# A change to a kernel

A Trainium2 kernel in Tile. Each change is traced through the code before it is run; then its result is given, and at the end why.

## The inputs

From the reference program:

~~~python
D_MODEL = 1024
BATCH = 1
SEQ = 256
DEPTH = 2
CTX_LEN = 256
GRID_W = 64
CONV_DIM = 512
CONV_K = 31
NA_HEADS = 8
HEAD_DIM = 64
NA_DIM = NA_HEADS * HEAD_DIM
NA_KH_MAX = 8
NA_KW = 16
ROPE_THETA = 10000.0
FFN_DIM = 2816
FFN_CONV_K = 3
N_BRANCH = 2
EPS = 1e-6
GLU_END = 2 * CONV_DIM
QKV_END = GLU_END + 3 * NA_DIM
IN_DIM = QKV_END + N_BRANCH * D_MODEL
N_MIXERS = 2
SB_HEADS = 16
SB_HEAD_DIM = D_MODEL // SB_HEADS
Q_BLOCK = 128
D_RNN = (D_MODEL * 5) // 4
LRU_BLOCKS = 10
LRU_BLOCK_W = D_RNN // LRU_BLOCKS
CONV_W = 4
LRU_C = 8.0
D_FF = ((8 * D_MODEL // 3 + 127) // 128) * 128
N_SUB = 3
MACARON_W = 0.5
N_SB_LAYERS = (DEPTH + 1) // 2
N_LRU_LAYERS = DEPTH // 2
_drawn_inputs = setup_inputs
def setup_inputs(seed=0):
    out = dict(first_inputs(seed))
    for name, value in second_inputs(seed + 1).items():
        if name != "x":
            out[name + "_2"] = value
    return out
def setup_inputs(seed=0):
    import zlib
    import numpy as np
    out = dict(_drawn_inputs(seed))
    spreads = {}
    factors = {'norm1_g': 8.0,
     'conv_dw_b': 6.096,
     'conv_ln_g': 8.0,
     'conv_ln_b': 8.0,
     'na_rpb': 8.0,
     'norm2_g': 5.443,
     'ffn_dw_b': 4.849,
     'lru_b_r_2': 7.524,
     'lru_b_i_2': 3.331,
     'final_norm_g_2': 2.803}
    for name, (base, spread) in spreads.items():
        noise = np.random.default_rng([zlib.crc32(name.encode()), seed]).standard_normal(out[name].shape)
        drawn = base * np.exp(spread * noise) if base else spread * noise
        out[name] = jnp.asarray(drawn.astype(out[name].dtype))
    for name, factor in factors.items():
        out[name] = (out[name] * factor).astype(out[name].dtype)
    return out
~~~

## The kernel

This version passes the check below. Parts that the changes do not touch are left out, as marked.

~~~python
import math
from contextlib import ExitStack
import numpy as np
import concourse.bass as bass
import concourse.tile as tile
from concourse import mybir
from concourse._compat import with_exitstack
F32 = mybir.dt.float32
F32R = mybir.dt.float32r
AF = mybir.ActivationFunctionType
ALU = mybir.AluOpType
AX = mybir.AxisListType
P = 128
D = 1024
T = 256
KD = 8
FFN = 2816
KF = 22
CK = 31
CPAD = 15
UW = T + 2 * CPAD
RNN = 1280
KR = 10
EPS = 1e-6
NEG = -1.0e30
N_HALVES = 562
FILL_NS = 15000
C_ID, C_ONE, C_R, C_U, C_TRI, C_COS, C_SIN = 0, 128, 256, 384, 512, 640, 896
NC_COLS = 1152
_VEC = [
# ... lines 31 to 38 left out
VO = {}
# ... lines 40 to 43 left out
NV_COLS = _o
class Weights:
    AHEAD_LOAD = 3
    AHEAD_SPLIT = 2
    def __init__(self, nc, pool_raw, pool_hl, dram):
        self.nc, self.pr, self.ph, self.dram = nc, pool_raw, pool_hl, dram
        self.pos = 0
        self.order = []
        self.raw = {}
        self.hl = {}
        self.n_load = 0
        self.n_split = 0
    def load_to(self, i):
        while self.n_load <= min(i, N_HALVES - 1):
            t = self.pr.tile([P, 1024], F32, tag="raw", name="raw")
            self.nc.sync.dma_start(out=t, in_=self.dram[self.n_load])
            self.raw[self.n_load] = t
            self.n_load += 1
    def split_to(self, i):
        while self.n_split <= min(i, N_HALVES - 1):
            self.load_to(self.n_split)
            r = self.raw.pop(self.n_split)
            h = self.ph.tile([P, 1024], F32R, tag="whi", name="whi")
            l = self.ph.tile([P, 1024], F32R, tag="wlo", name="wlo")
            self.nc.scalar.copy(h, r)
            self.nc.vector.tensor_tensor(l, r, h.bitcast(F32), op=ALU.subtract)
            self.hl[self.n_split] = (h, l)
            self.n_split += 1
            self.load_to(self.n_split + self.AHEAD_LOAD - 1)
    def block(self, key, r0, c0, n=1):
        half, o = divmod(self.pos, 8)
        assert o + n <= 8
        self.split_to(half + self.AHEAD_SPLIT)
        if o == 0:
            self.hl.pop(half - 1, None)
        h, l = self.hl[half]
        self.order.append((key, r0, c0, n))
        self.pos += n
        s = slice(o * P, (o + n) * P)
        return h[:, s], l[:, s]
@with_exitstack
def two_block_kernel(ctx: ExitStack, tc: tile.TileContext, order, xT_d, ctxT_d, wst, mv, vec_d, cst_d, rpb_d, wri_d, out_d):
    nc = tc.nc
    V, S, PE, G = nc.vector, nc.scalar, nc.tensor, nc.gpsimd
    one = ctx.enter_context(tc.tile_pool(name="one", bufs=1))
    praw = ctx.enter_context(tc.tile_pool(name="praw", bufs=4))
    phl = ctx.enter_context(tc.tile_pool(name="phl", bufs=3))
    pada = ctx.enter_context(tc.tile_pool(name="pada", bufs=4))
    ptmp = ctx.enter_context(tc.tile_pool(name="ptmp", bufs=8))
    pbig = ctx.enter_context(tc.tile_pool(name="pbig", bufs=2))
    psml = ctx.enter_context(tc.tile_pool(name="psml", bufs=6))
    pslot = ctx.enter_context(tc.tile_pool(name="pslot", bufs=1))
    pps = ctx.enter_context(tc.tile_pool(name="pps", bufs=5, space=bass.MemoryType.PSUM))
    cst = one.tile([P, NC_COLS], F32, name="cst")
    vec = one.tile([P, NV_COLS], F32, name="vec")
    xT = one.tile([P, KD, 2 * T], F32, name="xT")
    h_hi = one.tile([P, KD, 2 * T], F32R, name="h_hi")
    h_lo = one.tile([P, KD, 2 * T], F32R, name="h_lo")
    ssq = one.tile([P, 2 * T], F32, name="ssq")
    rstd = one.tile([P, 2 * T], F32, name="rstd")
    csil = one.tile([P, 24], F32, name="csil")
    crep = one.tile([P, 2, KD, 2, 16], F32, name="crep")
    mod = one.tile([P, 30 + 12, KD], F32, name="mod")
    eps_c = one.tile([P, 1], F32, name="eps_c")
    am = one.tile([P, 16, KD], F32, name="am")
    ident, ones = cst[:, C_ID:C_ID + P], cst[:, C_ONE:C_ONE + P]
    rmat, umat = cst[:, C_R:C_R + P], cst[:, C_U:C_U + P]
    cos_t, sin_t = cst[:, C_COS:C_COS + T], cst[:, C_SIN:C_SIN + T]
    def vcol(name, i, n=1):
        return vec[:, VO[name] + i:VO[name] + i + n]
    class Slots:
        def __init__(self, first, w, dt=F32):
            self.first, self.w, self.dt, self.t = first, w, dt, {}
        def __getitem__(self, i):
            per = 512 // self.w
            s = i // per
            if self.first + s >= 24:
                if not self.t:
                    self.t[0] = wide()
                return self.t[0][:, i * self.w:i * self.w + self.w]
            if s not in self.t:
                n = f"s{self.first + s}"
                self.t[s] = pslot.tile([P, 512], self.dt, tag=n, name=n)
            o = i % per * self.w
            return self.t[s][:, o:o + self.w]
    def wide():
        return pslot.tile([P, 2288], F32, tag="wide", name="wide")
    def tmp(w=512, dt=F32):
        return ptmp.tile([P, 512], dt, tag="tmp", name="tmp")[:, :w]
    def psum():
        return pps.tile([P, 512], F32, tag="ps", name="ps")
    W = Weights(nc, praw, phl, wst)
    order.append(W)
    mvq = []
    bg = []
    def pump(ns):
        while ns > 0 and bg:
            try:
                ns -= next(bg[0])
            except StopIteration:
                bg.pop(0)
    def finish(g):
        for _ in g:
            pass
        for lst in (bg, mvq):
            if g in lst:
                lst.remove(g)
    ada_loaded = {}
    ada_next = [2 * KD]
    def ada_first():
        for g in range(2):
            for k in range(KD):
                for h in range(2):
                    n = (g * KD + k) * 2 + h
                    if n < 24:
                        t = pslot.tile([P, 512], F32, tag=f"s{n}", name=f"s{n}")
                    elif n < 28:
                        if n == 24:
                            wd = wide()
                        t = wd[:, 512 * (n - 24):512 * (n - 23)]
                    else:
                        t = tmp()
                    nc.sync.dma_start(out=t, in_=mv[g, k, :, 512 * h:512 * h + 512])
                    ada_loaded[g * KD + k, h] = t
    def ada_load(n):
        while ada_next[0] < min(n, 30 * KD):
            g, k = divmod(ada_next[0], KD)
            t = pada.tile([P, 1024], F32, tag="ada", name="ada")
            nc.sync.dma_start(out=t, in_=mv[g, k])
            for h in range(2):
                ada_loaded[ada_next[0], h] = t[:, 512 * h:512 * h + 512]
            ada_next[0] += 1
    def matvec(g, cset, jobs):
        q = pps.tile([P, 512], F32, tag="mv", name="mv", bufs=2)
# ... lines 178 to 193 left out
        rows = pada.tile([P, 512], F32, tag="rows", name="rows", bufs=1)
        S.copy(rows, q)
        fin.append((g, rows, jobs))
    def finalize():
        g, rows, jobs = fin.pop(0)
        q = psum()
        for j in range(4):
            PE.transpose(q[:, j * P:j * P + P], rows[:, j * P:j * P + P], ident)
        qv = q.rearrange("p (j h e x) -> p h e j x", j=4, h=2, e=2)
        for v, slot, bcol in jobs:
            m = mod[:, slot, :].rearrange("p (h j) -> p h j", h=2)
            b = vec[:, bcol:bcol + KD].rearrange("p (h j) -> p h j", h=2)
            V.tensor_tensor(m, qv[:, :, 0, :, 16 * v], b, op=ALU.add)
            V.tensor_tensor(m, qv[:, :, 1, :, 16 * v], m, op=ALU.add)
    fin = []
    mv_tasks = {}
    for l in range(2):
        for j in range(6):
            jobs = [(0, l * 6 + j, VO["b_ada"] + 48 * l + 8 * j)]
            if l == 0 or j < 2:
                jobs.append((1, 30 + (j if l == 0 else 6 + j), VO["b_ada"] + 48 * l + 8 * j))
            mv_tasks[l * 6 + j] = matvec(l * 6 + j, 0, jobs)
    for l in range(2):
# ... lines 217 to 219 left out
    def fill(steps):
        while steps > 0 and mvq:
            try:
                if next(mvq[0]):
                    steps -= 1
            except StopIteration:
                mvq.pop(0)
    hooks = []
    since = [0]
    def tick(pe_ns):
        if fin:
            finalize()
        if hooks:
            try:
                next(hooks[0])
            except StopIteration:
                hooks.pop(0)
        since[0] += pe_ns
        if since[0] > FILL_NS:
            since[0] -= FILL_NS
            fill(1)
    def drain_hooks():
        while hooks:
            tick(0)
    def need(*slots):
        for s in slots:
            finish(mv_tasks[s])
            while any(f[0] <= s for f in fin):
                finalize()
    def ss_add(k, t0, t1):
        x = xT[:, k, t0:t1]
        if k == 0:
            S.activation(ssq[:, t0:t1], x, AF.Square)
        else:
            q = tmp(t1 - t0)
            S.activation(q, x, AF.Square)
            V.tensor_tensor(ssq[:, t0:t1], ssq[:, t0:t1], q, op=ALU.add)
    def rsqrt(y, q, n, width):
        S.activation(y, q, AF.Abs_reciprocal_sqrt, scale=1.0 / width, bias=eps_c)
        v, t = tmp(n), tmp(n)
        V.tensor_scalar(v, q, -0.5 / width, -0.5 * EPS, op0=ALU.mult, op1=ALU.add)
        V.tensor_tensor(t, y, y, op=ALU.mult)
        V.tensor_tensor(t, t, v, op=ALU.mult)
        V.scalar_tensor_tensor(y, t, 1.5, y, op0=ALU.add, op1=ALU.mult)
    def rstd_of(t0, t1, steps=3):
        n = t1 - t0
        fill(1)
        q = psum()
        PE.matmul(q[:, :n], lhsT=ones, rhs=ssq[:, t0:t1], start=True, stop=True)
        fill(steps - 1)
        rsqrt(rstd[:, t0:t1], q[:, :n], n, D)
    lazy = []
    def norm_split(segs):
        def one_tile(k):
            for t0, t1, a, sh in segs:
                hp = tmp(t1 - t0)
                V.scalar_tensor_tensor(
                    hp, xT[:, k, t0:t1], a[:, k:k + 1], rstd[:, t0:t1], op0=ALU.mult, op1=ALU.mult
                )
                s = sh[:, k:k + 1]
                S.activation(h_hi[:, k, t0:t1], hp, AF.Identity, bias=s)
                V.scalar_tensor_tensor(
                    h_lo[:, k, t0:t1], hp, s, h_hi[:, k, t0:t1].bitcast(F32), op0=ALU.add, op1=ALU.subtract
                )
        assert not lazy
        lazy.extend((one_tile, k) for k in range(KD))
    def scaled(slot, sc, g):
        a = am[:, slot]
        V.scalar_tensor_tensor(a, sc, 1.0, g, op0=ALU.add, op1=ALU.mult)
        return a
    def mm3(q, wb, rh, rl, start, stop):
        wh, wl = wb
        PE.matmul(q, lhsT=wh, rhs=rh, start=start, stop=False)
        PE.matmul(q, lhsT=wh, rhs=rl, start=False, stop=False)
        PE.matmul(q, lhsT=wl, rhs=rh, start=False, stop=stop)
    def proj(key, cols, ks, rhs, n, evac, pump_ns, r0=0, group=1):
        i = 0
        while i < len(cols):
            part = cols[i:i + group]
            i += len(part)
            ns = len(part) * len(ks) * 3 * n * 0.425
            qs = [psum() for _ in part]
            for j, k in enumerate(ks):
                for _ in range(2 if j == 0 else 1):
                    if lazy:
                        f, kk = lazy.pop(0)
                        f(kk)
                for q, c in zip(qs, part):
                    rh, rl = rhs(k)
                    mm3(q[:, :n], W.block(key, r0 + k * P, c), rh, rl, j == 0, j == len(ks) - 1)
                if group > 1:
                    pump(pump_ns * group / len(ks))
            if group == 1:
                pump(pump_ns)
            for c, q in zip(part, qs):
                evac(c, q)
            tick(ns)
            group = 1
    def hrhs(t0, t1):
        return lambda k: (h_hi[:, k, t0:t1], h_lo[:, k, t0:t1])
    def split_out(hi, lo, src):
        S.copy(hi, src)
        V.tensor_tensor(lo, src, hi.bitcast(F32), op=ALU.subtract)
    def seg_view(ap, ns):
        return ap.rearrange("p (s t) -> p s t", s=ns)
    def mixer1(l, first_group):
        n_tok = 2 * T if l == 0 else T
        ns = n_tok // T
        pz = 2500 if l == 0 else 900
        key = ("w_in", l)
        upad = wide()[:, :4 * ns * UW].rearrange("p (i s t) -> p i s t", s=ns, t=UW)
        cacc = Slots(0, n_tok)
        qT, kT, vt = Slots(4, 512), Slots(8, 512), Slots(12, 512)
        a_hi, a_lo = Slots(16, n_tok, F32R), Slots(20, n_tok, F32R)
        c_hi, c_lo = Slots(12, n_tok, F32R), Slots(0, n_tok, F32R)
        m_st, m_lo, m_hi = Slots(4, n_tok), Slots(4 if l == 0 else 8, n_tok, F32R), Slots(16, n_tok, F32R)
        for z in (slice(0, CPAD), slice(CPAD + T, UW)):
            V.memset(upad[:, :, :, z], 0.0)
        pend = {}
        def glu_evac(c, q):
            if c < 512:
                pend[c] = q
                return
            sg = tmp(n_tok)
            S.activation(sg, q[:, :n_tok], AF.Sigmoid)
            i = (c - 512) // P
            V.tensor_tensor(
                upad[:, i, :, CPAD:CPAD + T], seg_view(pend.pop(c - 512)[:, :n_tok], ns), seg_view(sg, ns), op=ALU.mult
            )
        def conv_task():
            for i in range(4):
                acc = seg_view(cacc[i], ns)
                for t in range(CK):
                    w = vcol("conv_dw", (l * CK + t) * 4 + i)
                    src = upad[:, i, :, t:t + T]
                    if t == 0:
                        S.activation(acc, src, AF.Identity, scale=w, bias=vcol("conv_dw_b", l * 4 + i))
                    else:
                        V.scalar_tensor_tensor(acc, src, w, acc, op0=ALU.mult, op1=ALU.add)
                        yield n_tok * 1.04 + 130
        cols = [c for i in range(4) for c in (P * i, 512 + P * i)]
        proj(key, cols, range(KD), hrhs(0, n_tok), n_tok, glu_evac, 0, group=4 if first_group else 1)
        conv = conv_task()
        bg.insert(0, conv)
        def rope(dst):
            yield
            rp = psum()
            PE.matmul(rp[:, :T], lhsT=rmat, rhs=dst, start=True, stop=True)
            t1 = tmp(T)
            V.tensor_tensor(t1, rp[:, :T], sin_t, op=ALU.mult)
            t2 = tmp(T)
            V.tensor_tensor(t2, dst, cos_t, op=ALU.mult)
            V.tensor_tensor(dst, t1, t2, op=ALU.add)
        def q_evac(c, q):
            i = (c - 1024) // P
            S.activation(qT[i][:, :n_tok], q[:, :n_tok], AF.Copy, scale=0.125)
            hooks.append(rope(qT[i][:, :T]))
        def k_evac(c, q):
            i = (c - 1536) // P
            S.copy(kT[i], q)
            hooks.append(rope(kT[i][:, :T]))
        proj(key, [1024 + P * i for i in range(4)], range(KD), hrhs(0, n_tok), n_tok, q_evac, pz)
        proj(key, [1536 + P * i for i in range(4)], range(KD), hrhs(0, 2 * T), 2 * T, k_evac, pz)
        def v_half(half):
            qs = [psum() for _ in range(4)]
            for k in range(KD):
                wh, wl = W.block(key, k * P, 2048 + 256 * half, 2)
                for c in range(4):
                    tk = slice(P * c, P * c + P)
                    PE.matmul(qs[c][:, :T], lhsT=h_hi[:, k, tk], rhs=wh, start=k == 0, stop=False)
                    PE.matmul(qs[c][:, :T], lhsT=h_lo[:, k, tk], rhs=wh, start=False, stop=False)
                    PE.matmul(qs[c][:, :T], lhsT=h_hi[:, k, tk], rhs=wl, start=False, stop=k == KD - 1)
                pump(pz * 0.5)
                if k % 2:
                    tick(2600)
            for c in range(4):
                S.copy(vt[c][:, 256 * half:256 * half + 256], qs[c][:, :T])
        units = [(0, i, qc) for i in range(4) for qc in range(2)]
        if l == 0:
            units += [(1, i, qc) for i in range(4) for qc in range(2)]
        probs, pts = {}, {}
        halves = [slice(0, 64), slice(64, P)]
        def stage_a(u):
            kind, i, qc = u
            tq = T * kind + P * qc
            qs = [psum() for _ in range(2)]
            for kc in ((0, 1) if kind == 0 else (1,)):
                o = kc * T if kind == 0 else 0
                for q, hp in zip(qs, halves):
                    PE.matmul(
                        q[:, o:o + T], lhsT=qT[i][hp, tq:tq + P], rhs=kT[i][hp, kc * T:kc * T + T], start=True, stop=True
                    )
            ss = []
            for e, q in enumerate(qs):
                if kind == 0:
                    b = psml.tile([P, T], F32, tag="rpb", name="rpb", bufs=2)
                    nc.sync.dma_start(out=b, in_=rpb_d[l, 2 * i + e, qc])
                    s = tmp()
                    S.copy(s[:, T:], q[:, T:])
                    V.tensor_tensor(s[:, :T], q[:, :T], b, op=ALU.add)
                else:
                    s = q[:, :T]
                ss.append(s)
            mxs = []
            for s in ss:
                mx = psml.tile([P, 1], F32, tag="mx", name="mx")
                V.tensor_reduce(mx, s, axis=AX.X, op=ALU.max, negate=True)
                mxs.append(mx)
            for e, s in enumerate(ss):
                p = s if kind == 0 else tmp(T)
                sm = psml.tile([P, 1], F32, tag="sm", name="sm")
                S.activation(p, s, AF.Exp, bias=mxs[e], accum_out=sm)
                probs[u, e] = p, sm
        def stage_n(u):
            for e in range(2):
                p, sm = probs[u, e]
                rc = psml.tile([P, 1], F32, tag="rc", name="rc")
                V.reciprocal(rc, sm)
                if e == 0:
                    S.activation(p, p, AF.Copy, scale=rc)
                else:
                    V.tensor_scalar(p, p, rc, None, op0=ALU.mult)
        def stage_b(u):
            kind, i, qc = u
            nch = 4 if kind == 0 else 2
            for e in range(2):
                p, _ = probs.pop((u, e))
                q = psum()
                for c in range(nch):
                    PE.transpose(q[:, c * P:c * P + P], p[:, c * P:c * P + P], ident)
                if qc == 0:
                    pts[kind, i, e] = pbig.tile([P, 4, T], F32, tag="pt", name="pt")
                S.copy(
                    pts[kind, i, e][:, :nch, qc * P:qc * P + P], q[:, :nch * P].rearrange("p (c q) -> p c q", q=P)
                )
        def stage_c(u):
            kind, i, qc = u
            if qc == 0:
                return
            pt = [pts.pop((kind, i, e)) for e in range(2)]
            o = pps.tile([P, 512], F32, tag="po", name="po", bufs=1)
            chs = range(4) if kind == 0 else range(2, 4)
            for j, c in enumerate(chs):
                for e in range(2):
                    hd = 2 * i + e
                    PE.matmul(
                        o[halves[e], :T], lhsT=vt[c][:, 64 * hd:64 * hd + 64], rhs=pt[e][:, j, :],
                        start=j == 0, stop=j == len(chs) - 1,
                    )
            ts = slice(T * kind, T * kind + T)
            split_out(a_hi[i][:, ts], a_lo[i][:, ts], o[:, :T])
        def unit_at(n):
            return units[n] if 0 <= n < len(units) else None
        v_half(0)
        drain_hooks()
        stage_a(units[0])
        v_half(1)
        stage_n(units[0])
        for n in range(1, len(units) + 3):
            if unit_at(n - 3):
                stage_c(units[n - 3])
            if unit_at(n - 2):
                stage_b(units[n - 2])
            if unit_at(n):
                stage_a(units[n])
            pump(700)
            if unit_at(n):
                stage_n(units[n])
            tick(3400)
        gt = Slots(12, n_tok)
        def gate_evac(c, q):
            S.activation(gt[((c - 2560) // P) % 4], q[:, :n_tok], AF.Sigmoid)
        def na_evac(c, q):
            j = c // P
            V.tensor_tensor(m_st[j], q[:, :n_tok], gt[j % 4], op=ALU.mult)
# ... lines 495 to 500 left out
            def chan_sum(src):
                t = tmp(n_tok)
                V.tensor_tensor(t, src(0), src(1), op=ALU.add)
                V.tensor_tensor(t, t, src(2), op=ALU.add)
                V.tensor_tensor(t, t, src(3), op=ALU.add)
                return t
# ... lines 507 to 529 left out
        gt = Slots(24, n_tok)
        hooks.append(conv_norm())
        def cv_evac(c, q):
            j = c // P
            t = tmp(n_tok)
            V.tensor_tensor(t, q[:, :n_tok], gt[j % 4], op=ALU.mult)
            t2 = tmp(n_tok)
            V.tensor_tensor(t2, t, m_st[j], op=ALU.add)
            split_out(m_hi[j], m_lo[j], t2)
# ... lines 539 to 548 left out
    def residual(gates):
        def evac(c, q):
            j = c // P
            for t0, t1, g in gates:
                V.scalar_tensor_tensor(
                    xT[:, j, t0:t1], q[:, t0:t1], g[:, j:j + 1], xT[:, j, t0:t1], op0=ALU.mult, op1=ALU.add
                )
            ss_add(j, gates[0][0], gates[-1][1])
        return evac
    def conv_ffn(l):
        n_tok = 2 * T if l == 0 else T
        ns = n_tok // T
        pz = 1500 if l == 0 else 600
        nk = 11 if l == 0 else 22
        u_hi = u_lo = None
        pend = {}
        def up_evac(c, q):
            nonlocal u_hi, u_lo
            i = c // P
            w = [vcol("ffn_dw", (l * 3 + t) * 44 + i) for t in range(3)]
            t = tmp(n_tok)
            S.activation(t, q[:, :n_tok], AF.Identity, scale=w[1], bias=vcol("ffn_dw_b", l * 44 + i))
            tv, qv = seg_view(t, ns), seg_view(q[:, :n_tok], ns)
            V.scalar_tensor_tensor(
                tv[:, :, 1:], qv[:, :, :T - 1], w[0], tv[:, :, 1:], op0=ALU.mult, op1=ALU.add
            )
            V.scalar_tensor_tensor(
                tv[:, :, :T - 1], qv[:, :, 1:], w[2], tv[:, :, :T - 1], op0=ALU.mult, op1=ALU.add
            )
            if i < 22:
                pend[i] = t
                return
            S.activation(t, t, AF.Silu)
            u = tmp(n_tok)
            V.tensor_tensor(u, t, pend.pop(i - 22), op=ALU.mult)
            split_out(u_hi[(i - 22) % nk], u_lo[(i - 22) % nk], u)
        need(l * 6 + 3, l * 6 + 4)
        segs = [(0, T, scaled(2, mod[:, l * 6 + 4], vcol("norm2_g", 8 * l, 8)), mod[:, l * 6 + 3])]
        if l == 0:
            segs.append((T, 2 * T, scaled(3, mod[:, 34], vcol("norm2_g", 0, 8)), mod[:, 33]))
        rstd_of(0, n_tok)
        norm_split(segs)
        need(l * 6 + 5)
        gates = [(0, T, mod[:, l * 6 + 5])]
        if l == 0:
            gates.append((T, 2 * T, mod[:, 35]))
        res = residual(gates)
        for hf in range(22 // nk):
            u_hi, u_lo = Slots(0, n_tok, F32R), Slots(11, n_tok, F32R)
            cols = [c for i in range(nk * hf, nk * hf + nk) for c in (P * i, P * (22 + i))]
            proj(("w_up", l), cols, range(KD), hrhs(0, n_tok), n_tok, up_evac, pz, group=4 if hf == 0 else 1)
            def down_evac(c, q):
                if hf == 22 // nk - 1:
                    return res(c, q)
                j = c // P
                for t0, t1, g in gates:
                    V.scalar_tensor_tensor(
                        xT[:, j, t0:t1], q[:, t0:t1], g[:, j:j + 1], xT[:, j, t0:t1], op0=ALU.mult, op1=ALU.add
                    )
            proj(("w_down", l), [P * j for j in range(KD)], range(nk), lambda k: (u_hi[k], u_lo[k]),
                 n_tok, down_evac, pz, r0=nk * hf * P)
    def sub_mod(l, j, what):
        return mod[:, 12 + 9 * l + 3 * j + what]
    def sub_norm(l, j):
        need(12 + 9 * l + 3 * j, 12 + 9 * l + 3 * j + 1)
        a = scaled(4, sub_mod(l, j, 1), vcol("norm_g_2", (l * 3 + j) * 8, 8))
        rstd_of(0, T)
        norm_split([(0, T, a, sub_mod(l, j, 0))])
    def sub_gate(l, j, half):
        need(12 + 9 * l + 3 * j + 2)
        g = am[:, 5]
        if half:
            V.tensor_scalar(g, sub_mod(l, j, 2), 1.0, 0.5, op0=ALU.add, op1=ALU.mult)
        else:
            V.tensor_scalar(g, sub_mod(l, j, 2), 1.0, None, op0=ALU.add)
        return [(0, T, g)]
    def swiglu(l, j, f):
        u_hi, u_lo = Slots(0, T, F32R), Slots(11, T, F32R)
        pend = {}
        def up_evac(c, q):
            i = c // P
            if i < 22:
                t = tmp(T)
                S.activation(t, q[:, :T], AF.Silu)
                pend[i] = t
                return
            u = tmp(T)
            V.tensor_tensor(u, q[:, :T], pend.pop(i - 22), op=ALU.mult)
            split_out(u_hi[i - 22], u_lo[i - 22], u)
        sub_norm(l, j)
        cols = [c for i in range(22) for c in (P * i, P * (22 + i))]
        proj(("ffn_w_gu_2", l, f), cols, range(KD), hrhs(0, T), T, up_evac, 700, group=4)
        res = residual(sub_gate(l, j, True))
        proj(("ffn_w_down_2", l, f), [P * i for i in range(KD)], range(22), lambda k: (u_hi[k], u_lo[k]),
             T, res, 2500)
    def stick_breaking(l, j):
        qT, kT = Slots(0, T), Slots(4, T)
        vt = Slots(8, 256)
        o_hi, o_lo = Slots(12, T, F32R), Slots(16, T, F32R)
        key = ("sb_w_qkv_2", 0)
        sub_norm(l, j)
        def q_evac(c, q):
            S.activation(qT[c // P], q[:, :T], AF.Copy, scale=0.125)
        def k_evac(c, q):
            S.copy(kT[(c - D) // P], q[:, :T])
        proj(key, [P * i for i in range(KD)], range(KD), hrhs(0, T), T, q_evac, 900, group=4)
        proj(key, [D + P * i for i in range(KD)], range(KD), hrhs(0, T), T, k_evac, 900)
        for part in range(4):
            qs = [psum() for _ in range(2)]
            for k in range(KD):
                wh, wl = W.block(key, k * P, 2048 + 256 * part, 2)
                for c in range(2):
                    tk = slice(P * c, P * c + P)
                    PE.matmul(qs[c][:, :T], lhsT=h_hi[:, k, tk], rhs=wh, start=k == 0, stop=False)
                    PE.matmul(qs[c][:, :T], lhsT=h_lo[:, k, tk], rhs=wh, start=False, stop=False)
                    PE.matmul(qs[c][:, :T], lhsT=h_hi[:, k, tk], rhs=wl, start=False, stop=k == KD - 1)
                pump(200)
            for c in range(2):
                S.copy(vt[4 * c + part], qs[c][:, :T])
        S.preload_act_table_set("natural_log_exp_and_others")
        ws = {}
        wd = wide()
        sps = [wd[:, 768 * e:768 * e + 768] for e in range(2)]
        neg = wd[:, 1536:1536 + P]
        zt = [xT[:, 3 * e:3 * e + 3, T:] for e in range(2)]
        V.tensor_scalar(neg, cst[:, C_TRI:C_TRI + P], -NEG, NEG, op0=ALU.mult, op1=ALU.add)
        dt = [Slots(20, 512), Slots(22, 512)]
        halves = [slice(0, 64), slice(64, P)]
        def stage_a(i):
            qs = [psum() for _ in range(2)]
            for q, hp in zip(qs, halves):
                PE.matmul(q[:, :T], lhsT=kT[i][hp, :P], rhs=qT[i][hp], start=True, stop=True)
            for q, hp in zip(qs, halves):
                PE.matmul(q[:, T:T + P], lhsT=kT[i][hp, P:], rhs=qT[i][hp, P:], start=True, stop=True)
            z = zt[i % 2]
            for e, q in enumerate(qs):
                V.tensor_tensor(z[:, e, :P], q[:, :P], neg, op=ALU.add)
                V.tensor_tensor(z[:, 2, P * e:P * e + P], q[:, T:T + P], neg, op=ALU.add)
                S.copy(z[:, e, P:], q[:, P:T])
            sp = sps[i % 2].rearrange("p (a t) -> p a t", t=T)
            S.activation(sp, z, AF.Abs)
            S.activation(sp, sp, AF.Exp, scale=-1.0)
            S.activation(sp, sp, AF.Ln, bias=1.0)
            V.scalar_tensor_tensor(sp, z, 0.0, sp, op0=ALU.max, op1=ALU.add)
        def heads(ap):
            return ap.rearrange("p (e t) -> p e t", e=2)
        def stage_b(i):
            sp, z = sps[i % 2], zt[i % 2]
            qa, qb = psum(), psum()
            PE.matmul(qa, lhsT=umat, rhs=sp[:, :512], start=True, stop=True)
            PE.matmul(heads(qa)[:, :, P:], lhsT=ones, rhs=sp[:, 512:], start=False, stop=True, skip_group_check=True)
            PE.matmul(qb[:, :T], lhsT=umat, rhs=sp[:, 512:], start=True, stop=True)
            da, db = dt[i % 2][0], dt[i % 2][1][:, :T]
            V.tensor_tensor(heads(da), z[:, :2], heads(qa), op=ALU.subtract)
            V.tensor_tensor(db, z[:, 2], qb[:, :T], op=ALU.subtract)
            S.activation(da, da, AF.Exp)
            S.activation(db, db, AF.Exp)
            ws[i] = da, db
        def stage_c(i):
            o = pps.tile([P, 512], F32, tag="po", name="po", bufs=1)
            da, db = ws.pop(i)
            cs = [slice(64 * ((2 * i + e) % 4), 64 * ((2 * i + e) % 4) + 64) for e in range(2)]
            for e in range(2):
                PE.matmul(o[halves[e], :T], lhsT=vt[i // 2][:, cs[e]], rhs=da[:, T * e:T * e + T], start=True, stop=True)
            for e in range(2):
                PE.matmul(o[halves[e], P:T], lhsT=vt[4 + i // 2][:, cs[e]], rhs=db[:, P * e:P * e + P],
                          start=False, stop=True, skip_group_check=True)
            split_out(o_hi[i], o_lo[i], o[:, :T])
        for n in range(KD + 2):
            if 0 <= n - 2 < KD:
                stage_c(n - 2)
            if 0 <= n - 1 < KD:
                stage_b(n - 1)
            if n < KD:
                stage_a(n)
            tick(3700)
        res = residual(sub_gate(l, j, False))
        proj(("sb_w_o_2", 0), [P * i for i in range(KD)], range(KD), lambda k: (o_hi[k], o_lo[k]),
             T, res, 900, group=4)
    def lambda_rates():
        lam = vcol("lru_lambda", 0, KR)
        sc = [psml.tile([P, KR], F32, tag=f"lam{i}", name=f"lam{i}", bufs=1) for i in range(5)]
        e, t, t2, a, s8 = sc
        V.tensor_scalar(t, lam, -1.0, None, op0=ALU.mult)
        V.tensor_tensor(t2, lam, t, op=ALU.min)
        S.activation(e, t2, AF.Exp)
        V.tensor_scalar(t2, e, 2.0, None, op0=ALU.add)
        V.reciprocal(t2, t2)
        V.tensor_tensor(e, e, t2, op=ALU.mult)
        V.tensor_tensor(t2, e, e, op=ALU.mult)
# ... lines 739 to 742 left out
        V.tensor_tensor(a, a, e, op=ALU.mult)
        V.tensor_scalar(a, a, 2.0, None, op0=ALU.mult)
        V.scalar_tensor_tensor(a, t, 0.0, a, op0=ALU.max, op1=ALU.add)
        V.tensor_scalar(s8, a, -8.0, None, op0=ALU.mult)
        V.tensor_scalar(a, a, 8.0, None, op0=ALU.mult)
        p8 = a
        return s8, p8
    def rglru(l, j):
        xc, rg, ig, gt = Slots(0, T), Slots(5, T), Slots(10, T), Slots(15, T)
# ... lines 752 to 757 left out
        def wri_block(n):
            t = wri[n // 4] if n < 16 else wd
            return t[:, n % 4 * P:n % 4 * P + P]
        y_hi, y_lo = Slots(0, T, F32R), Slots(5, T, F32R)
        key = ("lru_w_in_2", 0)
        sub_norm(l, j)
        for i in range(2):
            V.memset(hxs[i][:, :3], 0.0)
        def xb_evac(c, q):
            i = (c - RNN) // P
            hx = hxs[i % 2]
            V.tensor_copy(hx[:, 3:3 + T], q[:, :T])
            x = xc[i]
            S.activation(x, hx[:, 0:T], AF.Identity, scale=vcol("lru_conv_w", i), bias=vcol("lru_conv_b", i))
            for tap in range(1, 4):
                V.scalar_tensor_tensor(
                    x, hx[:, tap:tap + T], vcol("lru_conv_w", tap * KR + i), x, op0=ALU.mult, op1=ALU.add
                )
            later.append(i)
            if len(later) > 2:
                gates_of(later.pop(0))
        def gates_of(i):
            q = psum()
            PE.matmul(q[:, :T], lhsT=wri_block(i), rhs=xc[i], start=True, stop=True)
            PE.matmul(q[:, T:], lhsT=wri_block(KR + i), rhs=xc[i], start=True, stop=True)
            S.activation(rg[i], q[:, :T], AF.Sigmoid, bias=vcol("lru_b_r", i))
            S.activation(ig[i], q[:, T:], AF.Sigmoid, bias=vcol("lru_b_i", i))
            V.tensor_tensor(ig[i], ig[i], xc[i], op=ALU.mult)
        later = []
        proj(key, [RNN + P * i for i in range(KR)], range(KD), hrhs(0, T), T, xb_evac, 600)
        while later:
            gates_of(later.pop(0))
        def decay(i):
            S.activation(xc[i], rg[i], AF.Exp, scale=s8[:, i:i + 1])
            S.activation(rg[i], rg[i], AF.Tanh, scale=p8[:, i:i + 1])
            t = tmp(T)
            S.activation(t, xc[i], AF.Square)
            V.scalar_tensor_tensor(rg[i], t, 1.0, rg[i], op0=ALU.add, op1=ALU.mult)
        def scan(i):
            S.activation(rg[i], rg[i], AF.Sqrt)
            V.tensor_tensor(ig[i], ig[i], rg[i], op=ALU.mult)
            V.tensor_tensor_scan(ig[i], xc[i], ig[i], initial=0.0, op0=ALU.mult, op1=ALU.add)
        def output(i, src):
            t = tmp(T)
            S.activation(t, src, AF.Gelu_apprx_tanh)
            y = tmp(T)
            V.tensor_tensor(y, t, ig[i], op=ALU.mult)
            split_out(y_hi[i], y_lo[i], y)
        def gate_evac(c, q):
            i = c // P
            if i < 6:
                V.tensor_copy(gt[i], q[:, :T])
            if i < 3:
                for n in range(4 * i, min(KR, 4 * i + 4)):
                    decay(n)
            elif i < 5:
                for n in range(5 * (i - 3), 5 * (i - 2)):
                    scan(n)
            elif i == 5:
                for n in range(6):
                    output(n, gt[n])
            else:
                output(i, q[:, :T])
        proj(key, [P * i for i in range(KR)], range(KD), hrhs(0, T), T, gate_evac, 0)
        res = residual(sub_gate(l, j, False))
        proj(("lru_w_out_2", 0), [P * i for i in range(KD)], range(KR), lambda k: (y_hi[k], y_lo[k]),
             T, res, 900, group=4)
    with tc.manual_schedule():
        nc.sync.dma_start(out=vec, in_=vec_d)
        ada_first()
        nc.scalar.dma_start(out=xT[:, :, :T], in_=xT_d)
        nc.scalar.dma_start(out=xT[:, :, T:], in_=ctxT_d)
        nc.scalar.dma_start(out=cst, in_=cst_d)
        V.memset(eps_c, EPS)
        ada_load(2 * KD + 4)
        W.load_to(W.AHEAD_LOAD - 1)
        S.activation(csil, vec[:, :24], AF.Silu)
        for i, o in ((0, 0), (1, 8)):
            V.tensor_copy(crep[:, 0, :, i, :], csil[:, o:o + KD].unsqueeze(2).to_broadcast([P, KD, 16]))
# ... lines 837 to 840 left out
        for l in range(2):
# ... lines 842 to 848 left out
                (T, 2 * T, scaled(1, mod[:, cs + 1], n1), mod[:, cs]),
            ]
            rstd_of(0, 2 * T)
            norm_split(segs)
            mixer1(l, True)
            conv_ffn(l)
        rstd_of(0, T)
        for k in range(KD):
            V.scalar_tensor_tensor(
                xT[:, k, :T], xT[:, k, :T], vcol("final_norm_g", k), rstd[:, :T], op0=ALU.mult, op1=ALU.mult
            )
            ss_add(k, 0, T)
        for l in range(2):
            swiglu(l, 0, 0)
            (stick_breaking if l == 0 else rglru)(l, 1)
            swiglu(l, 2, 1)
        rstd_of(0, T)
        for k in range(KD):
            o = tmp(T)
            V.scalar_tensor_tensor(
                o, xT[:, k, :T], vcol("final_norm_g_2", k), rstd[:, :T], op0=ALU.mult, op1=ALU.mult
            )
            nc.sync.dma_start(out=out_d[k], in_=o)
# ... lines 872 to 892 left out
def _rpb(rpb):
    t = np.arange(T)
    r, c = t // 64, t % 64
    start = np.clip(c - 8, 0, 48)
    inside = (c[None, :] >= start[:, None]) & (c[None, :] < start[:, None] + 16)
    dr = r[None, :] - r[:, None] + 7
    dc = np.clip(c[None, :] - c[:, None] + 15, 0, 30)
    out = np.where(inside, rpb[:, :, dr, dc], np.float32(NEG))
    return np.ascontiguousarray(out.reshape(2, 8, 2, P, T))
def kernel(**inputs):
# ... lines 903 to 927 left out
    args = [nc.dram_tensor(f"in_{n}", s, F32, kind="ExternalInput").ap() for n, s in shapes.items()]
    args.append(nc.dram_tensor("out_0", (KD, P, T), F32, kind="ExternalOutput").ap())
    order = []
    with _tile.TileContext(nc) as tc:
        two_block_kernel(tc, order, *args)
    def mat(key):
        w = a[key[0]]
        for i in key[1:]:
            w = w[i]
        return w
# ... lines 938 to 940 left out
    for key, r0, c0, n in order[0].order:
        if key not in mats:
# ... lines 943 to 952 left out
~~~

## The check

Each version is built for the chip and then run in the instruction-level simulator with its race detector on. The run must end, and the outputs must be finite and agree with the reference within bounds. A version can fail by a data race, a semaphore race, a deadlock, NaN or inf, wrong values, a read of memory that it has not written, or a refusal by the build. The simulator fills memory that was never written with NaN and refuses most reads of bytes that still belong to an earlier tile. Tile gives a tile its slot at its first write; tiles of one tag take their slots in the order in which the code first writes them, while other ready work may be reordered; a deadlock over slots is found when the kernel is built. The race detector takes semaphore waits and drains, with what follows from them, as order. Queue order serves between TensorE's matmuls and transposes, except in the row-tile case below; on another engine it does not order a compute instruction's write after an earlier compute instruction's read, whatever the distance. It also counts as data races, when nothing orders them, two engines on one PSUM bank and 32-partition quadrant, reads included; two matmuls from different row tiles of one tiling mode into one bank and quadrant; and two Pool instructions in which different Q7 cores both read or both write the same 16 partitions, the cores being counted from each operand's start partition. A wait on an engine's compute instruction covers its earlier compute instructions. Most reads of SBUF or PSUM bytes last written under another tensor's name are refused, padding included.

## Change 1, to the kernel above

~~~diff
--- before.py
+++ after.py
@@ -90,17 +90,12 @@
     phl = ctx.enter_context(tc.tile_pool(name="phl", bufs=3))
     pada = ctx.enter_context(tc.tile_pool(name="pada", bufs=4))
     ptmp = ctx.enter_context(tc.tile_pool(name="ptmp", bufs=8))
-    pbig = ctx.enter_context(tc.tile_pool(name="pbig", bufs=2))
     psml = ctx.enter_context(tc.tile_pool(name="psml", bufs=6))
     pslot = ctx.enter_context(tc.tile_pool(name="pslot", bufs=1))
     pps = ctx.enter_context(tc.tile_pool(name="pps", bufs=5, space=bass.MemoryType.PSUM))
     cst = one.tile([P, NC_COLS], F32, name="cst")
     vec = one.tile([P, NV_COLS], F32, name="vec")
     xT = one.tile([P, KD, 2 * T], F32, name="xT")
-    h_hi = one.tile([P, KD, 2 * T], F32R, name="h_hi")
-    h_lo = one.tile([P, KD, 2 * T], F32R, name="h_lo")
-    ssq = one.tile([P, 2 * T], F32, name="ssq")
-    rstd = one.tile([P, 2 * T], F32, name="rstd")
     csil = one.tile([P, 24], F32, name="csil")
     crep = one.tile([P, 2, KD, 2, 16], F32, name="crep")
     mod = one.tile([P, 30 + 12, KD], F32, name="mod")
@@ -132,6 +127,17 @@
         return ptmp.tile([P, 512], dt, tag="tmp", name="tmp")[:, :w]
     def psum():
         return pps.tile([P, 512], F32, tag="ps", name="ps")
+    h_hi = h_lo = ssq = rstd = pbig = None
+    def open_block(stack, n_tok):
+        nonlocal h_hi, h_lo, ssq, rstd, pbig
+        b = n_tok // T
+        p = stack.enter_context(tc.tile_pool(name=f"blk{b}", bufs=1))
+        h_hi = p.tile([P, KD, n_tok], F32R, name=f"h_hi{b}")
+        h_lo = p.tile([P, KD, n_tok], F32R, name=f"h_lo{b}")
+        ssq = p.tile([P, n_tok], F32, name=f"ssq{b}")
+        rstd = p.tile([P, n_tok], F32, name=f"rstd{b}")
+        if n_tok > T:
+            pbig = stack.enter_context(tc.tile_pool(name="pbig", bufs=2))
     W = Weights(nc, praw, phl, wst)
     order.append(W)
     mvq = []
@@ -139,9 +145,13 @@
     def pump(ns):
         while ns > 0 and bg:
             try:
-                ns -= next(bg[0])
+                cost = next(bg[0])
             except StopIteration:
                 bg.pop(0)
+                continue
+            if not cost:
+                break
+            ns -= cost
     def finish(g):
         for _ in g:
             pass
@@ -225,8 +235,18 @@
             except StopIteration:
                 mvq.pop(0)
     hooks = []
+    deferred = []
+    now = [0]
     since = [0]
+    def after(n, fn):
+        deferred.append((now[0] + n, fn))
+    def run_deferred(every=False):
+        for d in [d for d in deferred if every or d[0] <= now[0]]:
+            deferred.remove(d)
+            d[1]()
     def tick(pe_ns):
+        now[0] += 1
+        run_deferred()
         if fin:
             finalize()
         if hooks:
@@ -246,10 +266,14 @@
             finish(mv_tasks[s])
             while any(f[0] <= s for f in fin):
                 finalize()
+    ss_last = [None]
     def ss_add(k, t0, t1):
         x = xT[:, k, t0:t1]
         if k == 0:
             S.activation(ssq[:, t0:t1], x, AF.Square)
+        elif k == KD - 1:
+            ss_last[0] = tmp(t1 - t0)
+            S.activation(ss_last[0], x, AF.Square)
         else:
             q = tmp(t1 - t0)
             S.activation(q, x, AF.Square)
@@ -265,7 +289,8 @@
         n = t1 - t0
         fill(1)
         q = psum()
-        PE.matmul(q[:, :n], lhsT=ones, rhs=ssq[:, t0:t1], start=True, stop=True)
+        PE.matmul(q[:, :n], lhsT=ones, rhs=ssq[:, t0:t1], start=True, stop=False)
+        PE.matmul(q[:, :n], lhsT=ones, rhs=ss_last[0], start=False, stop=True)
         fill(steps - 1)
         rsqrt(rstd[:, t0:t1], q[:, :n], n, D)
     lazy = []
@@ -307,7 +332,7 @@
                 for q, c in zip(qs, part):
                     rh, rl = rhs(k)
                     mm3(q[:, :n], W.block(key, r0 + k * P, c), rh, rl, j == 0, j == len(ks) - 1)
-                if group > 1:
+                if group > 1 and not lazy:
                     pump(pump_ns * group / len(ks))
             if group == 1:
                 pump(pump_ns)
@@ -336,6 +361,7 @@
         for z in (slice(0, CPAD), slice(CPAD + T, UW)):
             V.memset(upad[:, :, :, z], 0.0)
         pend = {}
+        glu_done = [0]
         def glu_evac(c, q):
             if c < 512:
                 pend[c] = q
@@ -346,8 +372,11 @@
             V.tensor_tensor(
                 upad[:, i, :, CPAD:CPAD + T], seg_view(pend.pop(c - 512)[:, :n_tok], ns), seg_view(sg, ns), op=ALU.mult
             )
+            glu_done[0] += 1
         def conv_task():
             for i in range(4):
+                while i >= glu_done[0]:
+                    yield 0
                 acc = seg_view(cacc[i], ns)
                 for t in range(CK):
                     w = vcol("conv_dw", (l * CK + t) * 4 + i)
@@ -358,9 +387,9 @@
                         V.scalar_tensor_tensor(acc, src, w, acc, op0=ALU.mult, op1=ALU.add)
                         yield n_tok * 1.04 + 130
         cols = [c for i in range(4) for c in (P * i, 512 + P * i)]
-        proj(key, cols, range(KD), hrhs(0, n_tok), n_tok, glu_evac, 0, group=4 if first_group else 1)
         conv = conv_task()
         bg.insert(0, conv)
+        proj(key, cols, range(KD), hrhs(0, n_tok), n_tok, glu_evac, pz, group=4 if first_group else 1)
         def rope(dst):
             yield
             rp = psum()
@@ -389,7 +418,7 @@
                     PE.matmul(qs[c][:, :T], lhsT=h_hi[:, k, tk], rhs=wh, start=k == 0, stop=False)
                     PE.matmul(qs[c][:, :T], lhsT=h_lo[:, k, tk], rhs=wh, start=False, stop=False)
                     PE.matmul(qs[c][:, :T], lhsT=h_hi[:, k, tk], rhs=wl, start=False, stop=k == KD - 1)
-                pump(pz * 0.5)
+                pump(pz * 0.3)
                 if k % 2:
                     tick(2600)
             for c in range(4):
@@ -470,12 +499,14 @@
             split_out(a_hi[i][:, ts], a_lo[i][:, ts], o[:, :T])
         def unit_at(n):
             return units[n] if 0 <= n < len(units) else None
-        v_half(0)
         drain_hooks()
         stage_a(units[0])
+        v_half(0)
+        stage_n(units[0])
+        stage_a(units[1])
         v_half(1)
-        stage_n(units[0])
-        for n in range(1, len(units) + 3):
+        stage_n(units[1])
+        for n in range(2, len(units) + 3):
             if unit_at(n - 3):
                 stage_c(units[n - 3])
             if unit_at(n - 2):
@@ -578,10 +609,12 @@
             if i < 22:
                 pend[i] = t
                 return
-            S.activation(t, t, AF.Silu)
-            u = tmp(n_tok)
-            V.tensor_tensor(u, t, pend.pop(i - 22), op=ALU.mult)
-            split_out(u_hi[(i - 22) % nk], u_lo[(i - 22) % nk], u)
+            a, uh, ul = pend.pop(i - 22), u_hi, u_lo
+            def gate():
+                S.activation(t, t, AF.Silu)
+                V.tensor_tensor(t, t, a, op=ALU.mult)
+            after(1, gate)
+            after(2, lambda: split_out(uh[(i - 22) % nk], ul[(i - 22) % nk], t))
         need(l * 6 + 3, l * 6 + 4)
         segs = [(0, T, scaled(2, mod[:, l * 6 + 4], vcol("norm2_g", 8 * l, 8)), mod[:, l * 6 + 3])]
         if l == 0:
@@ -605,6 +638,7 @@
                     V.scalar_tensor_tensor(
                         xT[:, j, t0:t1], q[:, t0:t1], g[:, j:j + 1], xT[:, j, t0:t1], op0=ALU.mult, op1=ALU.add
                     )
+            run_deferred(True)
             proj(("w_down", l), [P * j for j in range(KD)], range(nk), lambda k: (u_hi[k], u_lo[k]),
                  n_tok, down_evac, pz, r0=nk * hf * P)
     def sub_mod(l, j, what):
@@ -632,13 +666,14 @@
                 S.activation(t, q[:, :T], AF.Silu)
                 pend[i] = t
                 return
-            u = tmp(T)
-            V.tensor_tensor(u, q[:, :T], pend.pop(i - 22), op=ALU.mult)
-            split_out(u_hi[i - 22], u_lo[i - 22], u)
+            u = pend.pop(i - 22)
+            V.tensor_tensor(u, q[:, :T], u, op=ALU.mult)
+            after(1, lambda: split_out(u_hi[i - 22], u_lo[i - 22], u))
         sub_norm(l, j)
         cols = [c for i in range(22) for c in (P * i, P * (22 + i))]
         proj(("ffn_w_gu_2", l, f), cols, range(KD), hrhs(0, T), T, up_evac, 700, group=4)
         res = residual(sub_gate(l, j, True))
+        run_deferred(True)
         proj(("ffn_w_down_2", l, f), [P * i for i in range(KD)], range(22), lambda k: (u_hi[k], u_lo[k]),
              T, res, 2500)
     def stick_breaking(l, j):
@@ -653,18 +688,6 @@
             S.copy(kT[(c - D) // P], q[:, :T])
         proj(key, [P * i for i in range(KD)], range(KD), hrhs(0, T), T, q_evac, 900, group=4)
         proj(key, [D + P * i for i in range(KD)], range(KD), hrhs(0, T), T, k_evac, 900)
-        for part in range(4):
-            qs = [psum() for _ in range(2)]
-            for k in range(KD):
-                wh, wl = W.block(key, k * P, 2048 + 256 * part, 2)
-                for c in range(2):
-                    tk = slice(P * c, P * c + P)
-                    PE.matmul(qs[c][:, :T], lhsT=h_hi[:, k, tk], rhs=wh, start=k == 0, stop=False)
-                    PE.matmul(qs[c][:, :T], lhsT=h_lo[:, k, tk], rhs=wh, start=False, stop=False)
-                    PE.matmul(qs[c][:, :T], lhsT=h_hi[:, k, tk], rhs=wl, start=False, stop=k == KD - 1)
-                pump(200)
-            for c in range(2):
-                S.copy(vt[4 * c + part], qs[c][:, :T])
         S.preload_act_table_set("natural_log_exp_and_others")
         ws = {}
         wd = wide()
@@ -714,13 +737,29 @@
                 PE.matmul(o[halves[e], P:T], lhsT=vt[4 + i // 2][:, cs[e]], rhs=db[:, P * e:P * e + P],
                           start=False, stop=True, skip_group_check=True)
             split_out(o_hi[i], o_lo[i], o[:, :T])
-        for n in range(KD + 2):
-            if 0 <= n - 2 < KD:
-                stage_c(n - 2)
-            if 0 <= n - 1 < KD:
-                stage_b(n - 1)
+        def v_part(part):
+            qs = [psum() for _ in range(2)]
+            for k in range(KD):
+                wh, wl = W.block(key, k * P, 2048 + 256 * part, 2)
+                for c in range(2):
+                    tk = slice(P * c, P * c + P)
+                    PE.matmul(qs[c][:, :T], lhsT=h_hi[:, k, tk], rhs=wh, start=k == 0, stop=False)
+                    PE.matmul(qs[c][:, :T], lhsT=h_lo[:, k, tk], rhs=wh, start=False, stop=False)
+                    PE.matmul(qs[c][:, :T], lhsT=h_hi[:, k, tk], rhs=wl, start=False, stop=k == KD - 1)
+                pump(200)
+            for c in range(2):
+                S.copy(vt[4 * c + part], qs[c][:, :T])
+        for e in range(2):
+            v_part(2 * e)
+            stage_a(e)
+            v_part(2 * e + 1)
+        for n in range(KD + 1):
             if n < KD:
-                stage_a(n)
+                stage_b(n)
+            if n + 2 < KD:
+                stage_a(n + 2)
+            if n > 0:
+                stage_c(n - 1)
             tick(3700)
         res = residual(sub_gate(l, j, False))
         proj(("sb_w_o_2", 0), [P * i for i in range(KD)], range(KD), lambda k: (o_hi[k], o_lo[k]),
@@ -766,7 +805,7 @@
         def xb_evac(c, q):
             i = (c - RNN) // P
             hx = hxs[i % 2]
-            V.tensor_copy(hx[:, 3:3 + T], q[:, :T])
+            S.copy(hx[:, 3:3 + T], q[:, :T])
             x = xc[i]
             S.activation(x, hx[:, 0:T], AF.Identity, scale=vcol("lru_conv_w", i), bias=vcol("lru_conv_b", i))
             for tap in range(1, 4):
@@ -782,7 +821,7 @@
             PE.matmul(q[:, T:], lhsT=wri_block(KR + i), rhs=xc[i], start=True, stop=True)
             S.activation(rg[i], q[:, :T], AF.Sigmoid, bias=vcol("lru_b_r", i))
             S.activation(ig[i], q[:, T:], AF.Sigmoid, bias=vcol("lru_b_i", i))
-            V.tensor_tensor(ig[i], ig[i], xc[i], op=ALU.mult)
+            G.tensor_tensor(ig[i], ig[i], xc[i], op=ALU.mult)
         later = []
         proj(key, [RNN + P * i for i in range(KR)], range(KD), hrhs(0, T), T, xb_evac, 600)
         while later:
@@ -802,27 +841,27 @@
             S.activation(t, src, AF.Gelu_apprx_tanh)
             y = tmp(T)
             V.tensor_tensor(y, t, ig[i], op=ALU.mult)
-            split_out(y_hi[i], y_lo[i], y)
+            after(1, lambda: split_out(y_hi[i], y_lo[i], y))
         def gate_evac(c, q):
             i = c // P
-            if i < 6:
-                V.tensor_copy(gt[i], q[:, :T])
+            if i < 5:
+                S.copy(gt[i], q[:, :T])
             if i < 3:
                 for n in range(4 * i, min(KR, 4 * i + 4)):
                     decay(n)
             elif i < 5:
                 for n in range(5 * (i - 3), 5 * (i - 2)):
                     scan(n)
-            elif i == 5:
-                for n in range(6):
-                    output(n, gt[n])
             else:
                 output(i, q[:, :T])
+                output(i - 5, gt[i - 5])
         proj(key, [P * i for i in range(KR)], range(KD), hrhs(0, T), T, gate_evac, 0)
         res = residual(sub_gate(l, j, False))
+        run_deferred(True)
         proj(("lru_w_out_2", 0), [P * i for i in range(KD)], range(KR), lambda k: (y_hi[k], y_lo[k]),
              T, res, 900, group=4)
-    with tc.manual_schedule():
+    with tc.manual_schedule(), ExitStack() as blocks:
+        open_block(blocks, 2 * T)
         nc.sync.dma_start(out=vec, in_=vec_d)
         ada_first()
         nc.scalar.dma_start(out=xT[:, :, :T], in_=xT_d)
@@ -852,6 +891,8 @@
             norm_split(segs)
             mixer1(l, True)
             conv_ffn(l)
+        blocks.close()
+        open_block(blocks, T)
         rstd_of(0, T)
         for k in range(KD):
             V.scalar_tensor_tensor(
~~~

### Trace

**Step 1. Hunks in order.**
1. Pool `pbig` is no longer kernel-long, and tiles `h_hi`, `h_lo`, `ssq`, `rstd` leave the kernel-long pool `one`.
2. `open_block(stack, n_tok)` makes them in a pool `blk{b}` and rebinds the names; `pbig` is made only for `n_tok > T`.
3. `pump` stops on a cost of 0.
4. `after` and `run_deferred` are added; `tick` advances `now` and runs due work.
5. `ss_add` puts the k == 7 square into `ss_last[0]`, tag `tmp`; `rstd_of` sums it through a second matmul into the same `ps` bank.
6. `proj` pumps in a group only when `lazy` is empty.
7. `conv_task` waits on `glu_done` and starts before the GLU projection.
8. The `v_half` pump shrinks; two `stage_a` units are placed around `v_half`.
9. `conv_ffn` defers gate and split; `swiglu` defers the split.
10. `stick_breaking`: V projection becomes `v_part`; the stage order changes.
11. `rglru`: copies go to the scalar engine, one product to GpSimd, outputs are reordered.
12. Main body: `open_block(blocks, 2 * T)` at the start; `blocks.close()` and `open_block(blocks, T)` before the `rstd_of(0, T)` that follows the two layers.

**Step 2. Block opening: who writes each name before its first read?** In the first block `ssq` is tile `ssq2`, 512 columns. Python resolves `ssq` at call time through `nonlocal`, so `ss_add` writes whichever tile is bound then. The opening `ss_add` calls lie in left-out lines before `rstd_of(0, 2 * T)`. Within the layers, `residual` calls `ss_add(j, gates[0][0], gates[-1][1])` for j = 0..7: j = 0 writes `ssq2`, j = 1..6 add to it, j = 7 fills `ss_last[0]`. For l = 0 the range is 0..512 in `conv_ffn`, matching the next `rstd_of(0, 2 * T)`. For l = 1, `conv_ffn` has `gates = [(0, T, ...)]`, so the range is 0..256.

Follow the last trip. `conv_ffn(1)` has `nk = 22`, one half, and its `down_evac` returns `res(c, q)`. Its j = 0 square goes to `ssq2[:, :256]`, and j = 1..6 accumulate there. The loop over l ends. Then:

`blocks.close()`, `open_block(blocks, T)`, `rstd_of(0, T)`.

`open_block` executes `ssq = p.tile([P, n_tok], F32, name=f"ssq{b}")` with b = 1, so `ssq` is now `ssq1`, newly made. `rstd_of` runs `fill(1)`, takes a bank, and issues `PE.matmul(q[:, :n], lhsT=ones, rhs=ssq[:, t0:t1], start=True, stop=False)`. Is there any write of `ssq1` between? `fill` only steps the matvec generators; their partly unseen body was made for ada products, and the printed callers give it no reason to touch `ssq`. The next writer is `ss_add(0, 0, T)` in the final-norm loop, which comes after this `rstd_of`. So the sums of channels 0..6 remain in the closed `ssq2`, and the matmul reads a tile with no writer.

**Step 3. Could the bytes happen to coincide?** `blk1` may be placed over `blk2`'s space, but its layout differs: `h_hi1` takes 8 KiB per partition instead of 16 KiB, likewise `h_lo1`, so `ssq1` would fall near offset 16 KiB, inside the old `h_lo2`, if placed from the same base. Even at equal addresses the bytes belong to another tensor's name, which the check refuses. Either the bytes are stale or unwritten; no printed line makes the read good.

**Step 4. The same question for the other new names.** `rstd1` is written by `rsqrt` as `S.activation(y, q, ...)` before its use in the final norm. `h_hi1` and `h_lo1` are written by `one_tile` through `lazy` before the matmuls of `swiglu`'s projection that read them: two tiles pop at j = 0, one at each later j until `lazy` is empty, so tile k is ready at k. `pbig` is used only in `mixer1`. Of the names that `open_block` rebinds, only `ssq` carries data across the boundary.

**Step 5. `ss_last`: is the slot still live at the matmul?** It is one of 8 `tmp` slots. After j = 7 the projection calls only `tick`, and in `rstd_of` no `tmp` comes before the matmul. The two matmuls form one group: the first clears the bits of the bank with start, the second adds, as the Trainium skill's PSUM page describes for `first_mm`. Sizes agree on the printed calls: 256 after `conv_ffn(1)`, 512 after `conv_ffn(0)`.

**Step 6. Deferred work: slots and order.** In `conv_ffn`'s first group of four, the evacuations allocate t for columns 0, 22, 1, 23: four `tmp`. `tick` runs both gates (`now` + 1), the tick after that both splits, with one further `tmp` taken in between. Peak five or so, under 8. The closures capture `t`, `a`, `uh`, `ul`, `i` per call. `run_deferred(True)` comes before the down projection, so the last split is issued before its first reader in program order.

**Step 7. Convolution start.** Can `while i >= glu_done[0]: yield 0` spin? `pump` breaks on 0, and `glu_done` reaches 4 when the projection ends, before any later finish of the generator. Each `acc` reads `upad[:, i]` only after that channel's evacuation.

**Step 8. Attention and PSUM.** `drain_hooks()` empties the ropes first. `stage_a(units[0])` takes two `ps` banks whose readers are issued at once; `v_half` then holds four of five. Scores for two units hold four `tmp`. `stage_n(units[0])` precedes `stage_b(units[0])` at n = 2. In order.

**Step 9. Stick-breaking and rglru.** `v_part(0..3)` all precede the first `stage_c`. `stage_b(n)` reads `zt[n % 2]` before `stage_a(n + 2)` rewrites it. `G.tensor_tensor(ig[i], ig[i], xc[i], ...)` has SBUF operands only, which the Trainium skill's GPSIMD rules allow. For gates, i = 5..9 calls `output(i)` and `output(i - 5)`, covering 0..9, and `gt` is filled for 0..4.

**Step 10. Weighing.** The moved `ssq` is met on every schedule: the first `rstd_of` after the second `open_block` reads `ssq1`, and no printed line writes it earlier. No other place produced a fault. A builder refusal of a tile without a writer is conceivable but unsupported by the printed lines; the expected failure is a read of never-written or foreign bytes.

Verdict before the run: it reads memory that it has not written, or goes out of bounds (chance of passing: 3 in 100).

### Result

The version read memory that it had not written, or went out of bounds.

~~~text
RuntimeError: Attempt to read data for sbuf tensor ssq1_11486 (id: 1653) accessed memory that's potentially conflicting with
  - h_lo2_93 (line 136, id: 15)
~~~

## Trying a fix

Step 2 found this fault: `ssq1_11486` is read by `rstd_of(0, T)` while the sums stay in `ssq2`. Step 3's offset explains `h_lo2_93`: 16 KiB is where `h_lo2` began. The repair keeps `ssq` in `one`, across `blocks.close()`, without a copy.

~~~diff
--- before.py
+++ after.py
@@ -97,4 +97,5 @@
     vec = one.tile([P, NV_COLS], F32, name="vec")
     xT = one.tile([P, KD, 2 * T], F32, name="xT")
+    ssq = one.tile([P, 2 * T], F32, name="ssq")
     csil = one.tile([P, 24], F32, name="csil")
     crep = one.tile([P, 2, KD, 2, 16], F32, name="crep")
@@ -128,12 +129,11 @@
     def psum():
         return pps.tile([P, 512], F32, tag="ps", name="ps")
-    h_hi = h_lo = ssq = rstd = pbig = None
+    h_hi = h_lo = rstd = pbig = None
     def open_block(stack, n_tok):
-        nonlocal h_hi, h_lo, ssq, rstd, pbig
+        nonlocal h_hi, h_lo, rstd, pbig
         b = n_tok // T
         p = stack.enter_context(tc.tile_pool(name=f"blk{b}", bufs=1))
         h_hi = p.tile([P, KD, n_tok], F32R, name=f"h_hi{b}")
         h_lo = p.tile([P, KD, n_tok], F32R, name=f"h_lo{b}")
-        ssq = p.tile([P, n_tok], F32, name=f"ssq{b}")
         rstd = p.tile([P, n_tok], F32, name=f"rstd{b}")
         if n_tok > T:
~~~

The sums from `conv_ffn(1)` now reach the matmul in the same tile, and `rstd`, `h_hi` and `h_lo` are written again before use. The first block's space total is unchanged; the second holds 2 KiB per partition instead of 1, far below the first. The remaining risk is a fault that the stopped run hid in the changed stick-breaking or `rglru` order, where the printed lines show none. Chance of passing: 88 in 100.

The patched version passed the check.

The patch cures the fault: the sums of `conv_ffn(1)` now reach `rstd_of(0, T)` in one tile, and no wait or copy was added. It gives up the per-block size of `ssq`, 1 KiB per partition in the second block. The run, which was not on a chip, also shows that the tiles fit, but not the 16 KiB placement, which is only likely. By the printed lines, none of the other names that `open_block` rebinds carries data across the boundary.

## Why change 1 failed

The rule is the check's: most reads of bytes last written under another tensor's name are refused, and this matmul's read of `ssq1` is one of them. Rebinding a Python name to a new tile carries no data over. Before the change `ssq` was a single tile in the kernel-long pool `one`, so the last `residual` and the following `rstd_of` used the same bytes.

A chip would be harmed (not run): by the printed code, `ssq1` does not hold the squares of the first seven channel tiles when that `rstd_of` reads it, so the norm would be formed from leftover data plus the eighth tile's squares.

The trace in hindsight. The forecast before the first run was right. Step 2 decided it, and the 16 KiB offset of step 3 fits the tensor that the message names. Step 2 touched left-out code for the opening `ss_add` calls and for `matvec` under `fill`, and step 5's claim that no `tmp` precedes the matmul also leans on `matvec`. The result settles step 10's doubt: the build accepted `ssq1`, and the read was refused. The deferred work, convolution start and reordered stages stand in the patched version too, under the simulator.

To carry over. When a change moves long-lived tiles into pools that are closed and reopened with the names rebound, check for each name whether data written before the reopening is read after it, as the running sum `ssq` was here.
